# A change to a kernel

A Trainium2 kernel in Tile for eight cores. Each change is traced through the code before it is run; then its result is given, and at the end why.

## The reference

~~~python
import jax, jax.numpy as jnp
from jax import lax
import numpy as np
D_MODEL = 1024
BATCH = 1
SEQ = 1024
DEPTH = 1
CHUNK = 64
MIX_WIDTH = D_MODEL
CONV_CH = MIX_WIDTH // 2
CONV_WIDTH = 31
CONV_GROUPS = 8
HGRN_WIDTH = MIX_WIDTH - CONV_CH
HGRN_HEADS = 4
HGRN_DK = HGRN_WIDTH // HGRN_HEADS
HGRN_DV = HGRN_WIDTH // HGRN_HEADS
IN_COLS = 2 * CONV_CH + 4 * HGRN_WIDTH
D_FF = 4 * D_MODEL
RMS_EPS = 1e-6
GN_EPS = 1e-5
kernel_name = "hymba_conformer_hgrn2_adaln_block"
def _rms(x, w):
    xf = x.astype(jnp.float32)
    y = xf * lax.rsqrt(jnp.mean(xf * xf, axis=-1, keepdims=True) + RMS_EPS)
    return (y * w.astype(jnp.float32)).astype(x.dtype)
def _conv_mixer(u_val, u_gate, w_dw, b_dw, gn_gain, gn_bias):
    B, S, _ = u_val.shape
    u = u_val * jax.nn.sigmoid(u_gate)
    y = lax.conv_general_dilated(
        u, w_dw[:, None, :].astype(u.dtype), window_strides=(1,),
        padding=[(CONV_WIDTH - 1, 0)],
        dimension_numbers=("NWC", "WIO", "NWC"),
        feature_group_count=CONV_CH) + b_dw
    yf = y.astype(jnp.float32).reshape(B, S, CONV_GROUPS, CONV_CH // CONV_GROUPS)
    mu = jnp.mean(yf, axis=-1, keepdims=True)
    var = jnp.mean(jnp.square(yf - mu), axis=-1, keepdims=True)
    yf = ((yf - mu) * lax.rsqrt(var + GN_EPS)).reshape(B, S, CONV_CH)
    yf = yf * gn_gain.astype(jnp.float32) + gn_bias.astype(jnp.float32)
    return jax.nn.silu(yf).astype(u_val.dtype)
def _hgrn2(q, fl, i, g, lb, g_out):
    B, S, _ = q.shape
    N = S // CHUNK
    f32 = jnp.float32
    qf = jax.nn.silu(q.astype(f32))
    f = lb + (1.0 - lb) * jax.nn.sigmoid(fl.astype(f32))
    logf = jnp.log(f)
    k = 1.0 - f
    v = i.astype(f32)
    def to_chunks(t, d):
        return t.reshape(B, N, CHUNK, HGRN_HEADS, d).transpose(1, 0, 3, 2, 4)
    qc, kc, lc = to_chunks(qf, HGRN_DK), to_chunks(k, HGRN_DK), to_chunks(logf, HGRN_DK)
    vc = to_chunks(v, HGRN_DV)
    causal = jnp.tril(jnp.ones((CHUNK, CHUNK), dtype=bool))
    def step(state, inp):
        qb, kb, vb, lb_ = inp
        cum = jnp.cumsum(lb_, axis=2)
        diff = cum[:, :, :, None, :] - cum[:, :, None, :, :]
        decay = jnp.exp(jnp.where(causal[None, None, :, :, None], diff, -jnp.inf))
        att = jnp.einsum("bhtk,bhsk,bhtsk->bhts", qb, kb, decay)
        o = jnp.einsum("bhts,bhsv->bhtv", att, vb) + \
            jnp.einsum("bhtk,bhkv->bhtv", qb * jnp.exp(cum), state)
        last = cum[:, :, -1:, :]
        state = jnp.exp(last[:, :, 0, :])[..., None] * state + \
            jnp.einsum("bhsk,bhsv->bhkv", kb * jnp.exp(last - cum), vb)
        return state, o
    s0 = jnp.zeros((B, HGRN_HEADS, HGRN_DK, HGRN_DV), f32)
    _, oc = lax.scan(step, s0, (qc, kc, vc, lc))
    o = oc.transpose(1, 0, 3, 2, 4).reshape(B, S, HGRN_HEADS, HGRN_DV)
    o = _rms(o, g_out.reshape(HGRN_HEADS, HGRN_DV))
    o = o * jax.nn.silu(g.astype(f32).reshape(B, S, HGRN_HEADS, HGRN_DV))
    return o.reshape(B, S, HGRN_WIDTH).astype(q.dtype)
def setup_float32(seed: int = 0) -> dict:
    key = jax.random.key(0)
    ks = jax.random.split(key, 20)
    nrm = jax.random.normal
    L, D = DEPTH, D_MODEL
    return {
        "x": nrm(ks[0], (BATCH, SEQ, D), jnp.float32),
        "c": nrm(ks[1], (BATCH, D), jnp.float32),
        "w_ada": nrm(ks[2], (L, D, 6 * D), jnp.float32) * D ** -0.5,
        "b_ada": nrm(ks[3], (L, 6 * D), jnp.float32) * 0.02,
        "lb_logits": nrm(ks[4], (L + 1, HGRN_WIDTH), jnp.float32) * 0.1,
        "g_pre_mix": 1.0 + 0.02 * nrm(ks[5], (L, D), jnp.float32),
        "w_in": nrm(ks[6], (L, D, IN_COLS), jnp.float32) * D ** -0.5,
        "b_in": nrm(ks[7], (L, IN_COLS), jnp.float32) * 0.02,
        "w_dw": nrm(ks[8], (L, CONV_WIDTH, CONV_CH), jnp.float32) * CONV_WIDTH ** -0.5,
        "b_dw": nrm(ks[9], (L, CONV_CH), jnp.float32) * 0.02,
        "gn_gain": 1.0 + 0.02 * nrm(ks[10], (L, CONV_CH), jnp.float32),
        "gn_bias": nrm(ks[11], (L, CONV_CH), jnp.float32) * 0.02,
        "g_hgrn_out": 1.0 + 0.02 * nrm(ks[12], (L, HGRN_WIDTH), jnp.float32),
        "w_out": nrm(ks[13], (L, MIX_WIDTH, D), jnp.float32) * MIX_WIDTH ** -0.5,
        "g_post_mix": 1.0 + 0.02 * nrm(ks[14], (L, D), jnp.float32),
        "g_pre_ffn": 1.0 + 0.02 * nrm(ks[15], (L, D), jnp.float32),
        "w_up": nrm(ks[16], (L, D, D_FF), jnp.float32) * D ** -0.5,
        "w_down": nrm(ks[17], (L, D_FF, D), jnp.float32) * D_FF ** -0.5,
        "g_post_ffn": 1.0 + 0.02 * nrm(ks[18], (L, D), jnp.float32),
    }
def reference_float32(x, c, w_ada, b_ada, lb_logits, g_pre_mix, w_in, b_in, w_dw, b_dw, gn_gain,
              gn_bias, g_hgrn_out, w_out, g_post_mix, g_pre_ffn, w_up, w_down, g_post_ffn):
    lb_all = jnp.cumsum(jax.nn.softmax(lb_logits.astype(jnp.float32), axis=0), axis=0)
    c_act = jax.nn.silu(c)
    for l in range(DEPTH):
        mod = c_act @ w_ada[l] + b_ada[l]
        sh_m, sc_m, gt_m, sh_f, sc_f, gt_f = [m[:, None, :] for m in jnp.split(mod, 6, axis=-1)]
        h = _rms(x, g_pre_mix[l]) * (1.0 + sc_m) + sh_m
        p = h @ w_in[l] + b_in[l]
        o0 = 2 * CONV_CH
        cv = _conv_mixer(p[..., :CONV_CH], p[..., CONV_CH:o0],
                         w_dw[l], b_dw[l], gn_gain[l], gn_bias[l])
        W = HGRN_WIDTH
        hg = _hgrn2(p[..., o0:o0 + W], p[..., o0 + W:o0 + 2 * W],
                    p[..., o0 + 2 * W:o0 + 3 * W], p[..., o0 + 3 * W:o0 + 4 * W],
                    lb_all[l], g_hgrn_out[l])
        y = jnp.concatenate([cv, hg], axis=-1) @ w_out[l]
        x = x + gt_m * _rms(y, g_post_mix[l])
        h = _rms(x, g_pre_ffn[l]) * (1.0 + sc_f) + sh_f
        y = jnp.square(jax.nn.relu(h @ w_up[l])) @ w_down[l]
        x = x + gt_f * _rms(y, g_post_ffn[l])
    return x
_first_inputs = setup_float32
def setup_float32(seed=0):
    import zlib
    import numpy as np
    out = dict(_first_inputs(seed))
    spreads = {}
    factors = {'lb_logits': 8.0,
     'g_pre_mix': 4.89,
     'b_in': 4.216,
     'b_dw': 53.928,
     'gn_gain': 200.0,
     'gn_bias': 200.0,
     'g_hgrn_out': 63.8,
     'g_post_mix': 43.292,
     'g_pre_ffn': 59.916,
     'g_post_ffn': 80.921}
    for name, (base, spread) in spreads.items():
        noise = np.random.default_rng([zlib.crc32(name.encode()), seed]).standard_normal(out[name].shape)
        drawn = base * np.exp(spread * noise) if base else spread * noise
        out[name] = __import__('jax').numpy.asarray(drawn.astype(out[name].dtype))
    for name, factor in factors.items():
        out[name] = (out[name] * factor).astype(out[name].dtype)
    return out
_narrow_inputs = setup_float32
def setup_float32(seed=0):
    out = dict(_narrow_inputs(seed))
    wider = {'gn_gain': 5.5, 'gn_bias': 5.96, 'g_hgrn_out': 3.39, 'g_pre_ffn': 3.09, 'g_post_ffn': 3.58}
    for name, times in wider.items():
        mean = out[name].mean()
        out[name] = (mean + times * (out[name] - mean)).astype(out[name].dtype)
    return out
_drawn_inputs = setup_float32
def setup_float32(seed=0):
    import zlib
    import numpy as np
    out = dict(_drawn_inputs(seed))
    spreads = {}
    factors = {}
    for name, (base, spread) in spreads.items():
        noise = np.random.default_rng([zlib.crc32(name.encode()), seed]).standard_normal(out[name].shape)
        drawn = base * np.exp(spread * noise) if base else spread * noise
        out[name] = __import__('jax').numpy.asarray(drawn.astype(out[name].dtype))
    for name, factor in factors.items():
        out[name] = (out[name] * factor).astype(out[name].dtype)
    return out
def setup_inputs():
    return {k: jnp.asarray(v).astype(jnp.bfloat16) for k, v in setup_float32(0).items()}
def reference(**inputs):
    out = reference_float32(**{k: v.astype(jnp.float32) for k, v in inputs.items()})
    return jax.tree.map(lambda v: v.astype(jnp.bfloat16), out)
~~~

## The kernel

This version passes the check below. Parts that the changes do not touch are left out, as marked.

~~~python
from contextlib import ExitStack
import numpy as np
import ml_dtypes
import concourse.tile as tile
import concourse.bass as bass
from concourse import mybir
from concourse.libnrt import PhysicalAddress, get_dma_mask_from_physical, logical_to_physical_core_id
from concourse.replica_groups import get_hbm_peer
A = mybir.ActivationFunctionType
OP = mybir.AluOpType
BF = mybir.dt.bfloat16
F32 = mybir.dt.float32
U16 = mybir.dt.uint16
I32 = mybir.dt.int32
ALL = [list(range(8))]
ENG = mybir.EngineType
T = 128
H = 32
W = T + H
NB = 8
def input_shard_spec():
    every = ("core_a", "core_b", "hbm")
    return {"c": (None, every), "w_ada": (None, every, None),
            "w_up": (None, None, "hbm"), "w_down": (None, "hbm", None)}
# ... lines 25 to 35 stand in the diff
        rk[r, :, 0] = 0.0 if r == 0 else 1.0
        for j in range(8):
            rk[r, :, 1 + j] = 1.0 if j < r else 0.0
            rk[r, :, 9 + j] = 0.0 if j < r else -1e30
    rank_d = nc.inline_tensor(rk.reshape(1024, 17), name="k_rank")
    with (
        tc.sbuf_pool(name="cst", bufs=1) as cp,
# ... lines 43 to 45 left out
    ):
        def bank(name, shape=(128, 512), dt=F32):
            return psp.tile(list(shape), dt, name=name, tag="b")
        def sb(name, shape, dt=F32, tag=None):
            return cp.tile(list(shape), dt, name=name, tag=tag or name)
# ... lines 51 to 53 left out
        wa1 = sb("wa1", [128, 2048], BF)
        nc.sync.dma_start(out=wa1[:], in_=wada[:, 0:2048])
        win = ins["w_in"][0].rearrange("(k p) f -> p k f", p=128)
        COL = {"uv": 0, "ug": 512, "q": 1024, "fl": 1536, "i": 2048, "g": 2560}
# ... lines 58 to 62 left out
        mod2 = sb("mod2", [128, 8, 32])
        sall = sb("sall", [128, 8, 260], I32)
        cc1 = ctx.enter_context(tc.collective(replica_groups=ALL, shared_outs=[mod1[:], mod2[:], sall[:]], sems=3))
        wdmas = []
        SYNC = mybir.DependencyInfo(mybir.DependencyClass.Sync, mybir.DependencyReason.DATA)
        def wload(dst, src, depth=2, after=None):
            d = nc.sync.dma_start(out=dst, in_=src)
            if after is not None:
                tc.add_manual_dep(d.ins, after.ins.name, SYNC, reason="behind the exchange")
            elif len(wdmas) >= depth:
# ... lines 73 to 79 stand in the diff
        xh = sb("xh", [H, 1024], BF)
        nc.sync.dma_start(out=xh[:], in_=ins["x"][0, bass.ds((pid * 128 + 992) % 1024, H), :])
        def load_in(nm, after=None):
            t = wp.tile([128, 8, 512], BF, name="w_" + nm, tag="w")
            wload(t[:], win[:, :, COL[nm]:COL[nm] + 512], after=after)
            wt[nm] = t
        wout = ins["w_out"][0].rearrange("(k p) f -> p k f", p=128)
# ... lines 87 to 90 left out
        def pload(name, items, eng):
            t = sb(name, [128, 128], BF)
            at, rows = 0, {}
            for nm, ap in items:
                n = ap.shape[0]
                eng.dma_start(out=t[at:at + n, :], in_=ap)
                rows[nm] = (at, at + n)
                at += n
            return t, rows, at
        def pr(nm):
            return ins[nm].rearrange("o (k p) -> (o k) p", p=128)
        wdw = sb("wdw", [31, 512], BF)
        nc.gpsimd.dma_start(out=wdw[:], in_=ins["w_dw"][0])
        pack1, rows1, np1 = pload("pack1", (("b_ada", pr("b_ada")), ("g_pre_mix", pr("g_pre_mix")),
                                            ("lb", pr("lb_logits"))), nc.gpsimd)
        brow = sb("brow", [1, 3584], BF)
        nc.gpsimd.dma_start(out=brow[0:1, 0:3072], in_=ins["b_in"][:, :])
        nc.gpsimd.dma_start(out=brow[0:1, 3072:3584], in_=ins["b_dw"][:, :])
# ... lines 109 to 114 stand in the diff
        nc.vector.memset(omat[:], 1.0 / 128)
        onesm = sb("onesm", [128, 128], BF)
        nc.vector.memset(onesm[:], 1.0)
# ... lines 118 to 124 left out
        kp = sb("kp", [128, NB, 8, 64], BF, tag="kp8")
        nc.vector.memset(kp[:].rearrange("p i c t -> p (i c t)").bitcast(F32), 0.0)
# ... lines 127 to 130 left out
        cps = bank("cps", [128, 1])
        nc.tensor.matmul(cps[:], crow[0:1, :], ones_row[0:1, 0:1], start=True, stop=True)
        ce = sb("ce", [128, 1])
        nc.scalar.activation(ce[:], cps[:], A.Exp, scale=-1.0)
        nc.vector.tensor_scalar(ce[:], ce[:], 1.0, None, op0=OP.add)
# ... lines 136 to 138 left out
        def matvec(w, n, name):
            mp = bank(name, [128, n])
            for f in range(n):
                nc.tensor.matmul(mp[:, f:f + 1], w[:, f * 128:(f + 1) * 128], csil[:], start=True, stop=True)
            ms = sb(name + "_s", [128, n])
            return ms, nc.vector.tensor_copy(ms[:], mp[:])
        m1, m1i = matvec(wa1, 16, "m1")
        def gather(dst, src, i):
            cc1.remote_dma_broadcast_einops(dst[:], src[:], remote_sem=cc1.sems[i], repeat="R p f -> S p R f")
            cc1.wait_inc(cc1.sems[i], 16, acquire=[dst[:]])
        gather(mod1, m1, 0)
        pack2, rows2, np2 = pload("pack2", tuple((nm, pr(nm)) for nm in (
# ... lines 151 to 157 stand in the diff
        ups, dns, wo = [], [], []
        def load_up(j):
            t = wp.tile([128, 8, 512], BF, name=f"up{j}", tag="w")
            wload(t[:], wup[:, :, j * 512:(j + 1) * 512])
            ups.append(t)
        def load_dn(j):
            t = wp.tile([128, 4, 1024], BF, name=f"dn{j}", tag="w")
            wload(t[:], wdn[j])
            dns.append(t)
        def rstd(ssq, n, inv, eps, name):
            t = sb(name, [128, 1])
            nc.scalar.activation(t[0:n], ssq[0:n], A.Ln, bias=eps[0:n], scale=inv)
            nc.scalar.activation(t[0:n], t[0:n], A.Exp, scale=-0.5)
            return t
        junk = sb("junk", [128, 1024], BF)
        junk3 = sb("junk3", [H, 1024], BF, tag="cum")
        ssx = sb("ssx", [128, 2])
        ssh = sb("ssh", [128, 2])
        def ttr(out, a, acc):
            nc.vector.tensor_tensor_reduce(out, a, a, 1.0, 0.0, OP.mult, OP.add, acc)
        KO = (0, 4, 1, 5, 2, 6, 3, 7)
        def ttr2(a, b, acc):
            nc.vector.tensor_tensor_reduce(junk4[:], a, b, 1.0, 0.0, OP.mult, OP.add, acc)
# ... lines 181 to 187 stand in the diff
        nc.vector.tensor_tensor(ssx[:, 0:1], ssx[:, 0:1], ssx[:, 1:2], op=OP.add)
        ttr(junk3[:, 512:1024], xh[:, 512:1024], ssh[0:H, 1:2])
        rsx = rstd(ssx[:, 0:1], 128, 1.0 / 1024, eps6, "rsx")
        nc.vector.tensor_tensor(ssh[0:H, 0:1], ssh[0:H, 0:1], ssh[0:H, 1:2], op=OP.add)
        dgx = sb("dgx", [128, 128], BF)
        nc.vector.tensor_scalar(dgx[:], ident, rsx[:, 0:1], None, op0=OP.mult)
        rsh = rstd(ssh[:, 0:1], H, 1.0 / 1024, eps6, "rsh")
        dgh = sb("dgh", [H, H], BF)
        nc.vector.tensor_scalar(dgh[:], ident[0:H, 0:H], rsh[0:H, 0:1], None, op0=OP.mult)
        par = {}
        def unpack(pk, rows, n):
            pps = bank("pps", [128, n], BF)
            nc.tensor.transpose(pps[:], pk[0:n, :], ident[0:n, 0:n])
            pt = sb(f"par{n}", [128, n])
            nc.vector.tensor_copy(pt[:], pps[:])
            for nm, (x0, x1_) in rows.items():
                par[nm] = pt[:, x0:x1_]
        def P(nm, i=None):
            return par[nm] if i is None else par[nm][:, i:i + 1]
        unpack(pack1, rows1, np1)
        wdp = bank("wdp", [128, 4, 32], BF)
        for c in range(4):
            nc.tensor.transpose(wdp[:, c, 0:31], wdw[:, c * 128:(c + 1) * 128], ident[0:31, 0:31])
# ... lines 211 to 213 left out
        def build_wd(eng, c):
            for j0 in range(0, 31, 8):
                n = min(8, 31 - j0)
                if eng is nc.gpsimd:
                    eng.affine_select(out=wd[:, c, j0:j0 + n], in_=wdT16[:, c, j0:j0 + n, None].to_broadcast([128, n, 128]),
                                      compare_op=OP.is_equal, fill=0.0, base=0, pattern=[[0, n], [-1, 128]],
                                      channel_multiplier=1)
                else:
                    eng.tensor_tensor(wd[:, c, j0:j0 + n], ident[:, None, :].to_broadcast([128, n, 128]),
                                      wdT16[:, c, j0:j0 + n, None].to_broadcast([128, n, 128]), op=OP.mult)
# ... lines 224 to 230 stand in the diff
        xhp = bank("xhp", [128, 8, H])
        for k in range(8):
            nc.tensor.matmul(xhp[:, k, :], xh[:, k * 128:(k + 1) * 128], dgh[:], start=True, stop=True)
        hT = sb("hT", [128, 8, W], BF)
        def modulate():
            bsh, bsc = P("b_ada")[:, 0:8], P("b_ada")[:, 8:16]
            modv = sb("modv", [128, 16])
            nc.vector.tensor_reduce(modv[:], mod1[:].rearrange("p r f -> p f r"), mybir.AxisListType.X, OP.add)
            am = sb("am", [128, 8])
            bm = sb("bm", [128, 8])
            nc.vector.scalar_tensor_tensor(am[:], modv[:, 8:16], 1.0, bsc, op0=OP.add, op1=OP.add)
            nc.vector.tensor_tensor(am[:], am[:], P("g_pre_mix"), op=OP.mult)
            nc.vector.tensor_tensor(bm[:], modv[:, 0:8], bsh, op=OP.add)
            hh = sb("hh", [128, 8, H], F32, tag="yd0")
            nc.vector.tensor_tensor(hh[:], xhp[:], am[:, :, None].to_broadcast([128, 8, H]), op=OP.mult)
            nc.vector.tensor_tensor(hT[:, :, 0:H], hh[:], bm[:, :, None].to_broadcast([128, 8, H]), op=OP.add)
            for k in range(4):
                nc.vector.tensor_scalar(hT[:, k, H:W], xps[0][:, k, :], am[:, k:k + 1], bm[:, k:k + 1],
                                        op0=OP.mult, op1=OP.add)
            for k in range(4, 8):
                nc.scalar.activation(hT[:, k, H:W], xps[1][:, k - 4, :], A.Identity, bias=bm[:, k:k + 1],
                                     scale=am[:, k:k + 1])
        gps = [bank(f"gps{i}", [128, 2, W]) for i in range(2)]
        vps = [bank(f"vps{i}", [128, 2, W]) for i in range(2)]
        def bias_cm(nm, c, out, n, first):
            o = COL[nm] + c * 128
            nc.tensor.matmul(out, brow[0:1, o:o + 128], ones_row[0:1, 0:n], start=first, stop=False,
                             skip_group_check=True)
        def proj_cm(nm, c, out, n):
            for k in range(8):
                nc.tensor.matmul(out, wt[nm][:, k, c * 128:(c + 1) * 128], hT[:, k, W - n:W],
                                 start=False, stop=(k == 7), skip_group_check=True)
        for c in range(4):
# ... lines 264 to 281 stand in the diff
            nc.scalar.activation(e, e, A.Ln, bias=1.0)
            nc.scalar.activation(e, e, A.Exp, scale=-1.0)
        ue = [sb("ue0", [128, 2, W], F32, tag="xh"), sb("ue1", [128, 2, W])]
        u = sb("u", [128, 4, W], BF)
        fps = [bank(f"fps{i}", [128, 2, T]) for i in range(2)]
        for c in range(4):
            bias_cm("fl", c, fps[c // 2][:, c % 2, :], T, c % 2 == 0)
        for c in range(4):
            proj_cm("ug", c, gps[c // 2][:, c % 2, :], W)
            if c % 2:
                nc.scalar.activation(ue[c // 2][:], gps[c // 2][:], A.Exp, scale=-1.0)
                clampv(ue[c // 2][:], 1e18)
                lnexp(ue[c // 2][:])
        for c in range(4):
            proj_cm("uv", c, vps[c // 2][:, c % 2, :], W)
            if c % 2:
                i = c // 2
                nc.vector.tensor_tensor(u[:, 2 * i:2 * i + 2, :], vps[i][:], ue[i][:], op=OP.mult)
                nc.vector.tensor_scalar(u[:, 2 * i:2 * i + 2, 0:H], u[:, 2 * i:2 * i + 2, 0:H], rkt[:, 0:1], None,
                                        op0=OP.mult)
        fe = sb("fe", [128, 4, T], F32, tag="fe")
# ... lines 303 to 329 stand in the diff
                             start=(c % 2 == 0), stop=False, skip_group_check=True)
        def conv(c, js=range(31)):
# ... lines 332 to 399 stand in the diff
        yb, yd, ysq, yr, mps, vrs = ({} for _ in range(6))
# ... lines 401 to 416 stand in the diff
                             start=True, stop=True)
        def gn_rs(i):
# ... lines 419 to 481 stand in the diff
        nc.vector.tensor_tensor(lm[:], ldec.rearrange("p j h -> p h j"),
                                rkt[:, None, 1:9].to_broadcast([128, 4, 8]), op=OP.mult)
        for h in range(4):
            nc.vector.tensor_tensor_scan(lp[:, h, :], ones8[:], lm[:, h, :], 0.0, OP.mult, OP.add)
# ... lines 486 to 491 stand in the diff
            sj = sall[:, j, 0:256].bitcast(BF).rearrange("p (h v) -> p h v", h=4)
            if eng is nc.scalar:
                for h in range(4):
                    nc.scalar.activation(gj[:, h, :], sj[:, h, :], A.Copy, scale=lm[:, h, j:j + 1])
            else:
                eng.tensor_tensor(gj[:], sj, lm[:, :, j:j + 1].to_broadcast([128, 4, 128]), op=OP.mult)
# ... lines 498 to 506 stand in the diff
            for c in range(2):
                for i in range(NB):
                    t0 = c * 64 + 8 * i
# ... lines 510 to 552 stand in the diff
                                    compare_op=OP.is_equal, fill=0.0, base=0, pattern=[[0, 8], [-1, 128]],
                                    channel_multiplier=1)
            return dg
        def gate_rows(dg, name, tag):
            out = sb(name, [128, 1024], F32, tag=tag)
            for c in range(2):
                gp = bank(f"{name}_p{c}")
                nc.tensor.matmul(gp[:], onesm[:], dg[:, 4 * c:4 * c + 4, :].rearrange("p k f -> p (k f)"),
# ... lines 561 to 566 stand in the diff
        for i in range(2):
            for h in (2 * i, 2 * i + 1):
                nc.tensor.matmul(ops_[i][:, h % 2, :], v[:, h * 128:(h + 1) * 128], attS[:, h, :],
                                 start=(h % 2 == 0), stop=False, skip_group_check=True)
            for j in range(7):
                for h in (2 * i, 2 * i + 1):
                    nc.tensor.matmul(ops_[i][:, h % 2, :], gjt[j][:, h, :], qx[:, h, :], start=False, stop=(j == 6),
                                     skip_group_check=True)
            nc.scalar.activation(osq[:, hv[i], :], ops_[i][:], A.Square)
        for h in range(4):
            nc.vector.scalar_tensor_tensor(ge[:, h, :], ggp[:, h, :], P("g_hgrn_out", h), ge[:, h, :],
                                           op0=OP.mult, op1=OP.mult)
        y1 = [bank(f"y1{c}") for c in range(2)]
        hgT = sb("hgT", [128, 4, T], BF, tag="ab")
        def yproj(c, ks):
            for k in ks:
                src = cvT[:, k, :] if k < 4 else hgT[:, k - 4, :]
                nc.tensor.matmul(y1[c][:], src, wo[c][:, k, :], start=(k == 0), stop=(k == 7))
        yproj(0, range(2))
        oms = [bank(f"oms{i}", [128, 2, T]) for i in range(2)]
        orr = sb("orr", [128, 4, T], F32, tag="fr1")
        og = sb("og", [128, 4, T], F32, tag="lf")
        for i in range(2):
            nc.tensor.matmul(oms[i][:].rearrange("p c t -> p (c t)"), omat[:],
                             osq[:, hv[i], :].rearrange("p c t -> p (c t)"), start=True, stop=True)
            nc.scalar.activation(orr[:, hv[i], :], oms[i][:], A.Ln, bias=eps6[:])
            nc.scalar.activation(orr[:, hv[i], :], orr[:, hv[i], :], A.Exp, scale=-0.5)
            nc.vector.tensor_tensor(og[:, hv[i], :], ops_[i][:], ge[:, hv[i], :], op=OP.mult)
        for i in range(2):
            nc.vector.tensor_tensor(hgT[:, hv[i], :], og[:, hv[i], :], orr[:, hv[i], :], op=OP.mult)
# ... lines 597 to 604 left out
        tmp = sb("tmp", [128, 1024], BF, tag="cum")
        junk4 = sb("junk4", [128, 512], BF, tag="d2")
        dgt = gate_diag(1, "gtf")
        gtfp = [bank(f"gtf_p{c}") for c in range(2)]
# ... lines 609 to 613 left out
        nc.scalar.activation(junk[:, half[0]], y1[0][:], A.Square, accum_out=s2[:, 0:1])
        nc.scalar.activation(junk[:, half[0]], tmp[:, half[0]], A.Square, accum_out=s2[:, 2:3])
        ttr2(tmp[:, half[0]], xt[:, half[0]], s2[:, 4:5])
        nc.vector.tensor_tensor(tmp[:, half[1]], y1[1][:], gtm[:, half[1]], op=OP.mult)
        nc.scalar.activation(junk[:, half[1]], y1[1][:], A.Square, accum_out=s2[:, 1:2])
        nc.vector.tensor_scalar(s2[:, 0:1], s2[:, 0:1], 1.0 / 1024, 1e-6, op0=OP.mult, op1=OP.add)
        ttr2(tmp[:, half[1]], xt[:, half[1]], s2[:, 5:6])
        rm = sb("rm", [128, 1])
        nc.scalar.activation(rm[:], s2[:, 1:2], A.Ln, bias=s2[:, 0:1], scale=1.0 / 1024)
        nc.scalar.activation(rm[:], rm[:], A.Exp, scale=-0.5)
        ttr2(tmp[:, half[1]], tmp[:, half[1]], s2[:, 3:4])
        nc.vector.tensor_scalar(s2[:, 4:5], s2[:, 4:5], s2[:, 5:6], 2.0, op0=OP.add, op1=OP.mult)
        nc.vector.tensor_tensor(s2[:, 2:3], s2[:, 2:3], s2[:, 3:4], op=OP.add)
        nc.vector.scalar_tensor_tensor(s2[:, 6:7], s2[:, 2:3], rm[:, 0:1], s2[:, 4:5], op0=OP.mult, op1=OP.add)
        nc.vector.scalar_tensor_tensor(s2[:, 6:7], s2[:, 6:7], rm[:, 0:1], ssx[:, 0:1], op0=OP.mult, op1=OP.add)
# ... lines 629 to 632 left out
        nc.vector.tensor_scalar(dgf[:], ident, rf[:, 0:1], None, op0=OP.mult)
        nc.vector.tensor_scalar(dgr[:], ident, rf[:, 0:1], rm[:, 0:1], op0=OP.mult, op1=OP.mult)
        hps = [bank(f"hps{g}", [128, 4, T]) for g in range(2)]
        for n, (src, dg) in enumerate(((xt, dgf), (tmp, dgr))):
            for k in KO:
                nc.tensor.matmul(hps[k // 4][:, k % 4, :], src[:, k * 128:(k + 1) * 128], dg[:],
                                 start=(n == 0 and k % 4 == 0), stop=(n == 1), skip_group_check=True)
# ... lines 640 to 642 left out
        for k in range(4):
            nc.vector.tensor_scalar(h2[:, k, :], hps[0][:, k, :], af[:, k:k + 1], bfv[:, k:k + 1],
                                    op0=OP.mult, op1=OP.add)
            h2i = nc.scalar.activation(h2[:, k + 4, :], hps[1][:, k, :], A.Identity, bias=bfv[:, k + 4:k + 5],
                                       scale=af[:, k + 4:k + 5])
        gtf = sb("gtf", [128, 1024], F32, tag="wa1")
        for c in range(2):
            nc.scalar.activation(gtf[:, half[c]], gtfp[c][:], A.Copy)
        nc.gpsimd.tensor_tensor(x1[:], tmp[:], rm[:, 0:1].to_broadcast([128, 1024]), op=OP.mult)
        nc.gpsimd.tensor_tensor(x1[:], x1[:], xt[:], op=OP.add)
        h2p = sb("h2p", [128, 8, T], BF, tag="qe")
        yrecv = sb("yrecv", [128, 1024], BF, tag="dd")
# ... lines 655 to 670 left out
        def up(j, src, hid, name):
            p = bank(f"{name}{j}", [128, 4, T])
            for k in KO:
                for i in range(4):
                    nc.tensor.matmul(p[:, i, :], ups[j][:, k, i * 128:(i + 1) * 128], src[:, k, :],
                                     start=(k == 0 and i == 0), stop=(k == 7), skip_group_check=True)
            rl = cp.tile([128, 4, T], F32, name=f"rl{name}{j}", tag="kdif", bufs=3)
            nc.vector.tensor_scalar(rl[:], p[:], 0.0, None, op0=OP.max)
            nc.scalar.activation(hid[:, 4 * j:4 * j + 4, :], rl[:], A.Square)
# ... lines 680 to 685 left out
        yp = [bank(f"yp{c}") for c in range(2)]
        ysend = sb("ysend", [128, 1024], BF, tag="d2")
# ... lines 688 to 696 left out
        y2 = [bank(f"y2{c}") for c in range(2)]
        tmp2 = sb("tmp2", [128, 1024], F32, tag="gtm")
        for c in range(2):
# ... lines 700 to 702 left out
            nc.tensor.matmul(y2[c][:], ident, yrecv[:, half[c]], start=False, stop=True)
            nc.scalar.activation(junk[:, half[c]], y2[c][:], A.Square, accum_out=s2[:, 4 + c:5 + c])
            if c == 1:
                nc.vector.tensor_tensor(s2[:, 4:5], s2[:, 4:5], s2[:, 5:6], op=OP.add)
            nc.vector.tensor_tensor(tmp2[:, half[c]], y2[c][:], gtf[:, half[c]], op=OP.mult)
        ro = rstd(s2[:, 4:5], 128, 1.0 / 1024, eps6, "ro")
        ob = sb("ob", [128, 2, 512], BF, tag="fe")
        for c in range(2):
            nc.vector.scalar_tensor_tensor(ob[:, c, :], tmp2[:, half[c]], ro[:, 0:1], x1[:, half[c]],
                                           op0=OP.mult, op1=OP.add)
# ... lines 713 to 728 left out
~~~

## The check

Each version is built for the chip and then run in the instruction-level simulator with its race detector on. The run must end, and the outputs must be finite and agree with the reference within bounds. A version can fail by a data race, a semaphore race, a deadlock, NaN or inf, wrong values, a read of memory that it has not written, or a refusal by the build. The simulator fills memory that was never written with NaN and refuses most reads of bytes that still belong to an earlier tile. Tile gives a tile its slot at its first write; tiles of one tag take their slots in the order in which the code first writes them, while other ready work may be reordered; a deadlock over slots is found when the kernel is built.

## Change 1, to the kernel above

~~~diff
--- before.py
+++ after.py
@@ -25,11 +25,12 @@
 def kernel(tc, ins, outs):
     nc = tc.nc
     bfnp = ml_dtypes.bfloat16
-    consts = np.zeros((128, 384), np.float32)
+    consts = np.zeros((128, 512), np.float32)
     consts[:, 0:128] = np.eye(128)
     consts[0:64, 128:192] = 1.0 / 64
     consts[64:128, 192:256] = 1.0 / 64
     consts[:, 256:384] = (np.arange(128)[None, :] >= np.arange(128)[:, None])
+    consts[:, 384:512] = consts[:, 0:128] - consts[:, 128:256]
     const_d = nc.inline_tensor(consts.astype(bfnp), name="k_consts")
     rk = np.zeros((8, 128, 17), np.float32)
     for r in range(8):
@@ -73,7 +74,7 @@
                 tc.add_manual_dep(d.ins, wdmas[-depth].ins.name, SYNC, reason="bounded weight stream")
             wdmas.append(d)
             return d
-        cst = sb("cst", [128, 384], BF)
+        cst = sb("cst", [128, 512], BF)
         nc.scalar.dma_start(out=cst[:], in_=const_d[:, :])
         xt = sb("xt", [128, 1024], BF)
         nc.sync.dma_start(out=xt[:], in_=ins["x"][0, bass.ds(pid * 128, 128), :])
@@ -109,6 +110,7 @@
         ident = cst[:, 0:128]
         gmat = cst[:, 128:256]
         cmask = cst[:, 256:384].bitcast(U16)
+        cmat = cst[:, 384:512]
         ones_row = sb("ones_row", [1, W], BF)
         nc.vector.memset(ones_row[:], 1.0)
         omat = sb("omat", [128, 128], BF)
@@ -151,7 +153,7 @@
             "g_pre_ffn", "g_post_mix", "g_post_ffn", "gn_gain", "gn_bias", "g_hgrn_out")), nc.gpsimd)
         wload(wt["ug"][:, :, 0:256], win[:, :, COL["ug"]:COL["ug"] + 256], after=csil_i)
         wload(wt["ug"][:, :, 256:512], win[:, :, COL["ug"] + 256:COL["ug"] + 512], after=m1i)
-        for nm in ("uv", "fl", "i", "q", "g"):
+        for nm in ("uv", "fl", "i", "q"):
             load_in(nm)
         wa2 = wp.tile([128, 4096], BF, name="wa2", tag="w")
         wload(wa2[:], wada[:, 2048:6144])
@@ -181,7 +183,7 @@
         def warm(n):
             wps = bank("warm")
             for _ in range(n):
-                nc.tensor.matmul(wps[:, 0:384], ident, cst[:], start=True, stop=True, skip_group_check=True)
+                nc.tensor.matmul(wps[:, 0:384], ident, cst[:, 0:384], start=True, stop=True, skip_group_check=True)
         nc.scalar.activation(junk[:, 0:512], xt[:, 0:512], A.Square, accum_out=ssx[:, 0:1])
         ttr(junk[:, 512:1024], xt[:, 512:1024], ssx[:, 1:2])
         nc.scalar.activation(junk3[:, 0:512], xh[:, 0:512], A.Square, accum_out=ssh[0:H, 0:1])
@@ -224,7 +226,6 @@
         build_wd(nc.gpsimd, 0)
         build_wd(nc.gpsimd, 1)
         build_wd(nc.gpsimd, 2)
-        build_wd(nc.gpsimd, 3)
         xps = [bank(f"xps{g}", [128, 4, T]) for g in range(2)]
         for k in range(8):
             nc.tensor.matmul(xps[k // 4][:, k % 4, :], xt[:, k * 128:(k + 1) * 128], dgx[:], start=True, stop=True)
@@ -264,18 +265,22 @@
             bias_cm("ug", c, gps[c // 2][:, c % 2, :], W, c % 2 == 0)
             bias_cm("uv", c, vps[c // 2][:, c % 2, :], W, c % 2 == 0)
         modulate()
+        build_wd(nc.vector, 3)
         lbm = sb("lbm", [128, 4])
         nc.vector.tensor_tensor(lbm[:], P("lb")[:, 0:4], P("lb")[:, 4:8], op=OP.max)
         lbe = sb("lbe", [128, 2, 4])
         nc.vector.tensor_tensor(lbe[:, 0, :], P("lb")[:, 0:4], lbm[:], op=OP.subtract)
         nc.vector.tensor_tensor(lbe[:, 1, :], P("lb")[:, 4:8], lbm[:], op=OP.subtract)
+        lbl = sb("lbl", [128, 4])
+        nc.vector.tensor_copy(lbl[:], lbe[:, 1, :])
         nc.scalar.activation(lbe[:], lbe[:], A.Exp)
         nc.vector.tensor_tensor(lbm[:], lbe[:, 0, :], lbe[:, 1, :], op=OP.add)
+        lom = sb("lom", [128, 4])
+        nc.scalar.activation(lom[:], lbm[:], A.Ln)
         nc.vector.reciprocal(lbm[:], lbm[:])
         lb = sb("lb", [128, 4])
-        oml = sb("oml", [128, 4])
         nc.vector.tensor_tensor(lb[:], lbe[:, 0, :], lbm[:], op=OP.mult)
-        nc.vector.tensor_tensor(oml[:], lbe[:, 1, :], lbm[:], op=OP.mult)
+        nc.vector.tensor_tensor(lom[:], lbl[:], lom[:], op=OP.subtract)
         def clampv(e, c):
             nc.vector.tensor_scalar(e, e, c, None, op0=OP.min)
         def lnexp(e):
@@ -303,27 +308,35 @@
         lf = sb("lf", [128, 4, T], F32, tag="lf")
         fr1 = sb("fr1", [128, 4, T], F32, tag="fr1")
         cum = sb("cum", [128, 4, T])
-        kk = sb("kk", [128, 4, T], BF)
+        ck = sb("ck", [128, 4, T], F32, tag="wa1")
         kdec = sb("kdec", [128, 4, T], BF)
+        cl = sb("cl", [128, 4])
         hv = [slice(0, 2), slice(2, 4)]
-        def fl_exp(i):
-            nc.scalar.activation(fe[:, hv[i], :], fps[i][:], A.Exp, scale=-1.0)
-            clampv(fe[:, hv[i], :], 5e8)
+        def fl_max(i):
+            nc.vector.tensor_scalar(ck[:, hv[i], :], fps[i][:], -20.0, None, op0=OP.max)
         def fl_log(i):
+            nc.scalar.activation(fe[:, hv[i], :], ck[:, hv[i], :], A.Exp, scale=-1.0)
             for h in (2 * i, 2 * i + 1):
                 nc.scalar.activation(lf[:, h, :], fe[:, h, :], A.Ln, bias=1.0, scale=lb[:, h:h + 1])
             nc.scalar.activation(fr1[:, hv[i], :], fe[:, hv[i], :], A.Ln, bias=1.0)
+        def fl_cum(i):
             nc.vector.tensor_tensor(lf[:, hv[i], :], lf[:, hv[i], :], fr1[:, hv[i], :], op=OP.subtract)
-        def fl_cum(i):
+            nc.gpsimd.tensor_tensor(ck[:, hv[i], :], ck[:, hv[i], :], fr1[:, hv[i], :], op=OP.add)
             nc.vector.tensor_tensor_scan(cum[:, hv[i], :].rearrange("p h t -> p (h t)"),
                                          rmask[:, hv[i], :].rearrange("p h t -> p (h t)"),
                                          lf[:, hv[i], :].rearrange("p h t -> p (h t)"), 0.0, OP.mult, OP.add)
+            nc.vector.tensor_tensor(cl[:, hv[i]], cum[:, hv[i], T - 1], lom[:, hv[i]], op=OP.add)
+            nc.vector.tensor_tensor(ck[:, hv[i], :], ck[:, hv[i], :], cum[:, hv[i], :], op=OP.add)
+        def fl_dec(i):
+            for h in (2 * i, 2 * i + 1):
+                nc.scalar.activation(kdec[:, h, :], ck[:, h, :], A.Exp, scale=-1.0, bias=cl[:, h:h + 1])
         for c in range(4):
             proj_cm("fl", c, fps[c // 2][:, c % 2, :], T)
-        fl_exp(0)
+        fl_max(0)
         fl_log(0)
-        fl_exp(1)
+        fl_max(1)
         fl_log(1)
+        fl_cum(0)
         yps = [bank(f"yps{i}", [128, 2, T]) for i in range(2)]
         for c in range(4):
             nc.tensor.matmul(yps[c // 2][:, c % 2, :], brow[0:1, 3072 + c * 128:3200 + c * 128], ones_row[0:1, 0:T],
@@ -332,68 +345,61 @@
             for j in js:
                 nc.tensor.matmul(yps[c // 2][:, c % 2, :], wd[:, c, j, :], u[:, c, 2 + j:2 + j + T], start=False,
                                  stop=(j == 30), skip_group_check=True)
-        conv(0)
         ips = bank("ips", [128, 512])
         nc.tensor.matmul(ips[:], ones_row[0:1, 0:T], brow[0:1, COL["i"]:COL["i"] + 512], start=True, stop=False)
         for k in range(8):
             nc.tensor.matmul(ips[:], hT[:, k, H:W], wt["i"][:, k, :], start=False, stop=(k == 7))
-        fl_cum(0)
-        fl_cum(1)
-        for i in range(2):
-            nc.scalar.activation(fr1[:, hv[i], :], fr1[:, hv[i], :], A.Exp, scale=-1.0)
-            for h in (2 * i, 2 * i + 1):
-                nc.vector.scalar_tensor_tensor(kk[:, h, :], fe[:, h, :], oml[:, h:h + 1], fr1[:, h, :],
-                                               op0=OP.mult, op1=OP.mult)
-            for h in (2 * i, 2 * i + 1):
-                nc.scalar.activation(kdec[:, h, :], cum[:, h, :], A.Exp, scale=-1.0, bias=cum[:, h, T - 1:T])
-            nc.vector.tensor_tensor(kdec[:, hv[i], :], kdec[:, hv[i], :], kk[:, hv[i], :], op=OP.mult)
-        spk = sb("spk", [128, 260], I32)
-        nc.vector.tensor_copy(spk[:, 256:260].bitcast(F32), cum[:, :, T - 1])
         v = sb("v", [128, 512], BF)
         nc.scalar.activation(v[:], ips[:], A.Copy)
+        fl_dec(0)
+        fl_cum(1)
+        fl_dec(1)
+        spk = sb("spk", [128, 260], I32)
+        nc.gpsimd.tensor_copy(spk[:, 256:260].bitcast(F32), cum[:, :, T - 1])
+        conv(0)
+        conv(1, range(0, 7))
         kdp = bank("kdp", [128, 4, 128], BF)
+        kdT = sb("kdT", [128, 4, 128], BF)
         for h in range(4):
             nc.tensor.transpose(kdp[:, h, :], kdec[:, h, :], ident)
-        kdT = sb("kdT", [128, 4, 128], BF)
         nc.vector.tensor_copy(kdT[:], kdp[:])
-        conv(1, range(0, 14))
+        conv(1, range(7, 14))
         unpack(pack2, rows2, np2)
         sps = bank("sps", [128, 4, 128])
         for h in range(4):
             nc.tensor.matmul(sps[:, h, :], kdT[:, h, :], v[:, h * 128:(h + 1) * 128], start=True, stop=True)
         conv(1, range(14, 31))
-        cumc = cum[:].rearrange("p h (c t) -> p (h c) t", c=2)
+        ckc = ck[:].rearrange("p h (c t) -> p (h c) t", c=2)
         cumb = cum[:].rearrange("p h (n b) -> p (h n) b", b=8)
-        kkc = kk[:].rearrange("p h (c t) -> p (h c) t", c=2)
+        cr = sb("cr", [128, 4, 16])
+        crc = cr[:].rearrange("p h (c i) -> p (h c) i", c=2)
+        nc.vector.tensor_tensor(cr[:], cum[:].rearrange("p h (n b) -> p h n b", b=8)[:, :, :, 3],
+                                lom[:, :, None].to_broadcast([128, 4, 16]), op=OP.add)
+        cm = sb("cm", [128, 4])
+        nc.vector.tensor_tensor(cm[:], cum[:, :, 63], lom[:], op=OP.add)
         kd_ = {}
         def kdif(i):
             n = 8 * (i + 1)
             kd_[i] = cp.tile([128, 8, 64], F32, name=f"kdif{i}", tag="kdif", bufs=3)
-            nc.gpsimd.tensor_tensor(kd_[i][:, :, 0:n], cumc[:, :, 8 * i + 3:8 * i + 4].to_broadcast([128, 8, n]),
-                                    cumc[:, :, 0:n], op=OP.subtract)
+            nc.gpsimd.tensor_tensor(kd_[i][:, :, 0:n], crc[:, :, i:i + 1].to_broadcast([128, 8, n]),
+                                    ckc[:, :, 0:n], op=OP.subtract)
         def kexp(i):
             n = 8 * (i + 1)
             nc.scalar.activation(kp[:, i, :, 0:n], kd_[i][:, :, 0:n], A.Exp)
-        def kmul(i):
-            n = 8 * (i + 1)
-            nc.vector.tensor_tensor(kp[:, i, :, 0:n], kp[:, i, :, 0:n], kkc[:, :, 0:n], op=OP.mult)
         d2 = sb("d2", [128, 64, 8])
         dd = sb("dd", [128, 4, T])
         nc.vector.tensor_tensor(d2[:], cumb, cumb[:, :, 3:4].to_broadcast([128, 64, 8]), op=OP.subtract)
+        for i in range(4):
+            kdif(i)
         for i in range(3):
-            kdif(i)
             kexp(i)
-            kmul(i)
-        kdif(3)
-        kexp(3)
-        kmul(3)
         kdif(4)
-        kdif(5)
         spk_i = nc.scalar.activation(spk[:, 0:256].bitcast(BF), sps[:].rearrange("p h v -> p (h v)"), A.Copy)
         gather(sall, spk, 1)
+        load_in("g", after=spk_i)
         for c in range(2):
             t = wp.tile([128, 8, 512], BF, name=f"wo{c}", tag="w")
-            wload(t[:], wout[:, :, c * 512:(c + 1) * 512], after=spk_i if c == 0 else None)
+            wload(t[:], wout[:, :, c * 512:(c + 1) * 512])
             wo.append(t)
         load_up(0)
         cvT = sb("cvT", [128, 4, T], BF, tag="kdT")
@@ -401,16 +407,13 @@
         def gn_copy(i):
             yb[i] = sb(f"yb{i}", [128, 2, T], BF)
             nc.scalar.activation(yb[i][:], yps[i][:], A.Copy)
-        def gn_mean(i):
+        def gn_center(i):
             mps[i] = bank(f"mps{i}", [128, 2, T])
-            nc.tensor.matmul(mps[i][:].rearrange("p c t -> p (c t)"), gmat, yb[i][:].rearrange("p c t -> p (c t)"),
+            nc.tensor.matmul(mps[i][:].rearrange("p c t -> p (c t)"), cmat, yb[i][:].rearrange("p c t -> p (c t)"),
                              start=True, stop=True)
-        def gn_sub(i):
-            yd[i] = sb(f"yd{i}", [128, 2, T], F32, tag=f"yd{i}")
-            nc.vector.tensor_tensor(yd[i][:], yb[i][:], mps[i][:], op=OP.subtract)
         def gn_sq(i):
             ysq[i] = sb(f"ysq{i}", [128, 2, T], BF)
-            nc.scalar.activation(ysq[i][:], yd[i][:], A.Square)
+            nc.scalar.activation(ysq[i][:], mps[i][:], A.Square)
         def gn_var(i):
             vrs[i] = bank(f"vrs{i}", [128, 2, T])
             nc.tensor.matmul(vrs[i][:].rearrange("p c t -> p (c t)"), gmat, ysq[i][:].rearrange("p c t -> p (c t)"),
@@ -419,63 +422,69 @@
             yr[i] = sb(f"yr{i}", [128, 2, T])
             nc.scalar.activation(yr[i][:], vrs[i][:], A.Ln, bias=eps5[:])
             nc.scalar.activation(yr[i][:], yr[i][:], A.Exp, scale=-0.5)
-        def gn_aff(i):
-            nc.vector.tensor_tensor(yd[i][:], yd[i][:], yr[i][:], op=OP.mult)
+        def gn_gain(i):
+            yd[i] = sb(f"yd{i}", [128, 2, T], F32, tag=f"yd{i}")
             for c in range(2):
-                nc.vector.tensor_scalar(yd[i][:, c, :], yd[i][:, c, :], P("gn_gain", 2 * i + c),
-                                        P("gn_bias", 2 * i + c), op0=OP.mult, op1=OP.add)
-            nc.vector.tensor_scalar(yr[i][:], yd[i][:], -40.0, None, op0=OP.max)
+                nc.vector.scalar_tensor_tensor(yd[i][:, c, :], mps[i][:, c, :], P("gn_gain", 2 * i + c), yr[i][:, c, :],
+                                               op0=OP.mult, op1=OP.mult)
         def gn_silu(i):
-            nc.scalar.activation(yr[i][:], yr[i][:], A.Exp, scale=-1.0)
+            for c in range(2):
+                nc.scalar.activation(yr[i][:, c, :], yd[i][:, c, :], A.Exp, scale=-1.0,
+                                     bias=gnb[:, 2 * i + c:2 * i + c + 1])
+            clampv(yr[i][:], 1e18)
             lnexp(yr[i][:])
         def gn_out(i):
-            nc.vector.tensor_tensor(cvT[:, 2 * i:2 * i + 2, :], yd[i][:], yr[i][:], op=OP.mult)
+            for c in range(2):
+                nc.vector.scalar_tensor_tensor(cvT[:, 2 * i + c, :], yd[i][:, c, :], P("gn_bias", 2 * i + c),
+                                               yr[i][:, c, :], op0=OP.add, op1=OP.mult)
+        gnb = sb("gnb", [128, 4])
+        nc.vector.tensor_scalar(gnb[:], P("gn_bias"), -1.0, None, op0=OP.mult)
         qe = sb("qe", [128, 4, T], F32, tag="qe")
         qf = sb("qf", [128, 4, T], BF)
         qx = sb("qx", [128, 4, T], BF)
         ab = sb("ab", [128, 4, T], BF)
         q2 = sb("q2", [128, 4, T], BF)
+        m2, _ = matvec(wa2, 32, "m2")
         qps = bank("qps", [128, 4, T])
         for c in range(4):
             bias_cm("q", c, qps[:, c, :], T, c == 0)
+        kexp(3)
+        gn_copy(0)
         kexp(4)
-        kmul(4)
-        gn_copy(0)
+        kdif(5)
         kdif(6)
+        gather(mod2, m2, 2)
+        kdif(7)
+        nc.gpsimd.tensor_tensor(dd[:, :, 64:128], cum[:, :, 64:128], cum[:, :, 63:64].to_broadcast([128, 4, 64]),
+                                op=OP.subtract)
+        nc.gpsimd.tensor_tensor(dd[:, :, 0:64], cm[:, :, None].to_broadcast([128, 4, 64]), ck[:, :, 0:64],
+                                op=OP.subtract)
+        for c in range(2):
+            proj_cm("q", c, qps[:, c, :], T)
+        gn_center(0)
+        gn_sq(0)
         kexp(5)
-        kmul(5)
-        kdif(7)
-        nc.gpsimd.tensor_tensor(dd[:], cum[:], cum[:, :, 63:64].to_broadcast([128, 4, T]), op=OP.subtract)
-        nc.scalar.activation(q2[:].rearrange("p h t -> p (h t)"), d2[:].rearrange("p n b -> p (n b)"), A.Exp)
-        nc.scalar.activation(qx[:], cum[:], A.Exp)
-        for c in range(2):
-            proj_cm("q", c, qps[:, c, :], T)
-        gn_mean(0)
-        gn_sub(0)
-        gn_sq(0)
-        kexp(6)
-        kmul(6)
         for c in range(2, 4):
             proj_cm("q", c, qps[:, c, :], T)
         gn_var(0)
-        m2, _ = matvec(wa2, 32, "m2")
         nc.scalar.activation(qe[:], qps[:], A.Exp, scale=-1.0)
         clampv(qe[:], 1e18)
         gn_rs(0)
         lnexp(qe[:])
-        gather(mod2, m2, 2)
-        gn_aff(0)
+        gn_gain(0)
+        nc.scalar.activation(q2[:].rearrange("p h t -> p (h t)"), d2[:].rearrange("p n b -> p (n b)"), A.Exp)
+        kexp(6)
         kexp(7)
+        nc.scalar.activation(ab[:, :, 64:128], dd[:, :, 64:128], A.Exp)
+        nc.scalar.activation(ab[:, :, 0:64], dd[:, :, 0:64], A.Exp)
         nc.vector.tensor_tensor(qf[:], qps[:], qe[:], op=OP.mult)
         nc.vector.tensor_tensor(q2[:], q2[:], qf[:], op=OP.mult)
-        nc.scalar.activation(ab[:, :, 0:64], dd[:, :, 0:64], A.Exp, scale=-1.0)
-        nc.scalar.activation(ab[:, :, 64:128], dd[:, :, 64:128], A.Exp)
-        kmul(7)
-        nc.vector.tensor_tensor(ab[:, :, 0:64], ab[:, :, 0:64], kk[:, :, 0:64], op=OP.mult)
         nc.vector.tensor_tensor(ab[:, :, 64:128], ab[:, :, 64:128], qf[:, :, 64:128], op=OP.mult)
-        nc.vector.tensor_tensor(qx[:], qx[:], qf[:], op=OP.mult)
+        nc.scalar.activation(qx[:], cum[:], A.Exp)
         conv(2)
         conv(3)
+        gn_copy(1)
+        gn_silu(0)
         ldec = sall[:, :, 256:260].bitcast(F32)
         lm = sb("lm", [128, 4, 8])
         lp = sb("lp", [128, 4, 8])
@@ -486,6 +495,8 @@
         nc.vector.tensor_tensor(lm[:], lp[:, :, 7:8].to_broadcast([128, 4, 8]), lp[:], op=OP.subtract)
         nc.vector.tensor_tensor(lm[:], lm[:], rkt[:, None, 9:17].to_broadcast([128, 4, 8]), op=OP.add)
         nc.scalar.activation(lm[:], lm[:], A.Exp)
+        nc.vector.tensor_tensor(qx[:], qx[:], qf[:], op=OP.mult)
+        gn_out(0)
         gjt = {}
         def gscale(j, eng):
             gj = gjt[j] = cp.tile([128, 4, 128], BF, name=f"gj{j}", tag="gj", bufs=7)
@@ -498,9 +509,6 @@
         gscale(1, nc.gpsimd)
         gscale(3, nc.gpsimd)
         gscale(5, nc.gpsimd)
-        gn_silu(0)
-        gn_out(0)
-        gn_copy(1)
         gscale(0, nc.vector)
         aps_ = bank("aps", [128, 4, T])
         for h in range(4):
@@ -510,43 +518,43 @@
                     nc.tensor.matmul(aps_[c * 64:c * 64 + 64, h, t0:t0 + 8], kp[:, i, h * 2 + c, :],
                                      q2[:, h, t0:t0 + 8], start=True, stop=True)
             nc.tensor.matmul(aps_[0:64, h, 64:128], ab[:, h, 0:64], ab[:, h, 64:128], start=True, stop=True)
-        gn_mean(1)
-        gn_sub(1)
+        gn_center(1)
         gn_sq(1)
-        gscale(6, nc.scalar)
-        ggp = bank("ggp", [128, 4, T])
-        for c in range(4):
-            bias_cm("g", c, ggp[:, c, :], T, c == 0)
-        for c in range(2):
-            proj_cm("g", c, ggp[:, c, :], T)
         nc.vector.copy_predicated(attS[0:64], cmask[0:64, None, :].to_broadcast([64, 4, T]), aps_[0:64])
         nc.vector.copy_predicated(attS[64:128, :, 64:128], cmask[64:128, None, 64:128].to_broadcast([64, 4, 64]),
                                   aps_[64:128, :, 64:128])
+        ggp = bank("ggp", [128, 4, T])
+        for c in range(4):
+            bias_cm("g", c, ggp[:, c, :], T, c == 0)
+        for c in range(2):
+            proj_cm("g", c, ggp[:, c, :], T)
         gn_var(1)
         for c in range(2, 4):
             proj_cm("g", c, ggp[:, c, :], T)
+        gn_rs(1)
         gscale(2, nc.vector)
-        gn_rs(1)
-        gn_aff(1)
+        gn_gain(1)
         gscale(4, nc.vector)
+        gscale(6, nc.scalar)
+        gn_silu(1)
         ge = sb("ge", [128, 4, T], F32, tag="fe")
         nc.scalar.activation(ge[:], ggp[:], A.Exp, scale=-1.0)
         clampv(ge[:], 1e18)
-        gn_silu(1)
         lnexp(ge[:])
         gn_out(1)
         mod2v = sb("mod2v", [128, 32])
-        nc.vector.tensor_reduce(mod2v[:], mod2[:].rearrange("p r f -> p f r"), mybir.AxisListType.X, OP.add)
         mb = sb("mb", [128, 32])
-        nc.vector.tensor_tensor(mb[:], mod2v[:], P("b_ada")[:, 16:48], op=OP.add)
         ggs = sb("ggs", [128, 16])
-        nc.vector.tensor_tensor(ggs[:, 0:8], mb[:, 0:8], P("g_post_mix"), op=OP.mult)
-        nc.vector.tensor_tensor(ggs[:, 8:16], mb[:, 24:32], P("g_post_ffn"), op=OP.mult)
         gsb = sb("gsb", [128, 16], BF)
-        nc.vector.tensor_copy(gsb[:], ggs[:])
         af = sb("af", [128, 8])
-        nc.vector.scalar_tensor_tensor(af[:], mb[:, 16:24], 1.0, P("g_pre_ffn"), op0=OP.add, op1=OP.mult)
         bfv = mb[:, 8:16]
+        def modvec():
+            nc.vector.tensor_reduce(mod2v[:], mod2[:].rearrange("p r f -> p f r"), mybir.AxisListType.X, OP.add)
+            nc.vector.tensor_tensor(mb[:], mod2v[:], P("b_ada")[:, 16:48], op=OP.add)
+            nc.vector.tensor_tensor(ggs[:, 0:8], mb[:, 0:8], P("g_post_mix"), op=OP.mult)
+            nc.vector.tensor_tensor(ggs[:, 8:16], mb[:, 24:32], P("g_post_ffn"), op=OP.mult)
+            nc.vector.tensor_copy(gsb[:], ggs[:])
+            nc.vector.scalar_tensor_tensor(af[:], mb[:, 16:24], 1.0, P("g_pre_ffn"), op0=OP.add, op1=OP.mult)
         def gate_diag(i, name):
             dg = sb(name + "_d", [128, 8, 128], BF, tag="dg")
             nc.gpsimd.affine_select(out=dg[:], in_=gsb[:, 8 * i:8 * i + 8, None].to_broadcast([128, 8, 128]),
@@ -561,6 +569,7 @@
                                  start=True, stop=True)
                 nc.scalar.activation(out[:, c * 512:(c + 1) * 512], gp[:], A.Copy)
             return out
+        modvec()
         dgm = gate_diag(0, "gtm")
         ops_ = [bank(f"ops{i}", [128, 2, T]) for i in range(2)]
         osq = sb("osq", [128, 4, T], BF, tag="kdec")
~~~

### Trace

1. Hunks in order.
   - `consts`/`cst`: 384 to 512 columns; `cmat` is new at 384:512; `warm` is cut to `cst[:, 0:384]`.
   - `load_in("g")` moves behind `spk_i` (pool tag "w").
   - `build_wd(…, 3)` moves from gpsimd to vector.
   - `oml` is replaced by `lom`, with `lbl` added ([128,4] each).
   - `kk` is removed; `ck` F32 is added on tag "wa1"; `fl_max`, `fl_cum`, `fl_dec`, `cl` are new or rewritten.
   - `conv`, `ips`, `v`, `kdp` are reordered; the `spk` decay copy goes to gpsimd.
   - `kdif` reads `cr` and `ck`; `kmul` is gone; four `kdif` tiles are issued before `kexp(0)` on a tag with `bufs=3`.
   - Group norm: `gn_center`, `gn_sq`, `gn_gain`, `gn_silu`, `gn_out`, and new `gnb`.
   - `m2`, `gather(mod2, m2, 2)`, the `dd`/`ab`/`qx` work, `copy_predicated`, `gscale` and `modvec` are reordered.

2. Constants. `cmat` is `eye - gmat` half by half. For columns 0..63, rows 0..63 hold 63/64 or -1/64 and rows 64..127 hold 0; the second half mirrors this. 63/64 and 1/64 are exact in bf16. The matrix is symmetric, so `lhsT` needs no care. `const_d` and `cst` both have 512 columns, so the DMA shapes agree. The `warm` output is `wps[:, 0:384]` and its operand has 384 columns. This closes.

3. Weight slots. First writes on "w" were ug, uv, fl, i, q, g, wa2, wo0, wo1, up0; they become ug, uv, fl, i, q, wa2, g, wo0, wo1, up0. Can `g` wait on itself through `spk_i`? `spk_i` needs `sps`, which needs `kdT` and `v`, which need fl and i; none needs g. At `up0`, in code order, the unreleased tiles are q, wa2, g, wo0, wo1 and up0, the same six as before. For `wo0`, `wdmas[-2]` is wa2; for `wo1` it is g. No cycle. `wt["g"]` is set before the first `proj_cm("g", …)`.

4. `build_wd(nc.vector, 3)` takes the `else` branch: `ident` times the broadcast `wdT16`, both in SBUF from partition 0, giving the same diagonal blocks as `affine_select`. It is traced before `conv(3)`, its reader. Legal and ordered.

5. `lom`. `lbl` copies `lbe[:, 1, :]` before the in-place Exp. `lom = Ln(lbm)` reads the sum before `reciprocal` overwrites it, and Tile orders that overwrite behind the read. Then `lom = lbl - ln(sum)`, the log of the second softmax entry, i.e. log(1 - lb). Correct.

6. `ck`. With x clamped at -20, `fe = exp(-x)`, `fr1 = ln(1+fe)` and log k = lom - x - fr1. After `fl_cum`, `ck = x + fr1 + cum`, so log k - cum = lom - ck.
   - `kdec = exp(cl - ck)` with `cl = cum[T-1] + lom`: right.
   - `kdif(i) = cr - ck`, where `cr = cum[8n+3] + lom`. `cr` has 16 blocks; the view `(c i)` with c=2 gives i in 0..7 per chunk. For i=0 the reference is t=3, for i=4 t=35, for i=7 t=59: right.
   - `dd[:, :, 0:64] = cm - ck` with `cm = cum[63] + lom`, now exponentiated with scale +1: right.
   
   Gpsimd touches only `ck`, `fr1`, `cr`, `cum`, `cm`, `dd` and `spk`, all in SBUF, so the rule against PSUM holds.

7. Tag "wa1": `wa1` is 4096 B per partition, `ck` 2048 B, `gtf` 4096 B. `wa1` is last read by `matvec(wa1, …)`, before `fl_max`; `ck` is last read by `kdif(7)` and `dd`, before `gtf`. Closes. Dropping `kk` (1024 B) covers the new `cst` columns (256 B), `cr` (256 B) and the small vectors.

8. Do four `kdif` tiles on three slots deadlock? `kdif(3)` waits for the release of tile 0, hence for `kexp(0)`, which stands later in the code. `kexp(0)` is on ScalarE and needs only `kdif(0)` and the `kp` memset. Gpsimd waiting in front of `kdif(3)` does not block it, and slots go at first write. Afterwards `kdif(4)` follows `kexp(1)`; `kdif(5)`, `(6)`, `(7)` follow `kexp(2)`, `(3)`, `(4)`. No cycle.

9. PSUM banks. From `sps` on: `m2`, `qps`, `mps0`, `vrs0`, `aps`, `mps1`, `ggp`, `vrs1`. At `vrs0` the live set is `yps1`, `qps`, `mps0`, `vrs0`, plus `yps0`, `sps` and `m2` where their copies are late: at most seven. `mps0` now lives until `gn_gain(0)`, traced before `aps`. A cycle over banks does not appear. `gn_gain` has one PSUM tensor (`mps`) and `yr` in SBUF, within the one-PSUM-input limit.

10. Collectives: `sall` keeps index 1 and `mod2` index 2, each waited with 16. `m2` needs `wa2`, loaded ahead of `g`. No semaphore gains a second incrementer.

11. Group-norm arithmetic. Old: the affine result was bounded by `tensor_scalar(yr, yd, -40.0, op0=OP.max)` and only then went through `Exp, scale=-1.0`, so the exponent never exceeded 40. New: `Exp` is taken of `-yd + gnb`, i.e. of -(normalised * gain + bias), and `clampv(yr[i][:], 1e18)` comes after. Can the argument exceed fp32's limit of about 88.7? `gn_gain` is multiplied by 200, its mean staying near 200; `gn_bias` has a spread of about 0.02*200*5.96 = 24. The normalised convolution output has unit variance in each group of 64 channels, so a value of -1 gives roughly -200 and exp(200) overflows; values of -3 give exp(600). Every core has many such elements. `yr` therefore holds +inf between the Exp and the clamp.

12. Does the clamp close it? min(inf, 1e18) is 1e18; then `lnexp` gives about 1e-18 and `gn_out` a tiny finite value, so the final output would be right. The inf is nevertheless written to SBUF by the Exp instruction. The other sites that clamp after Exp (`ue`, `qe`, `ge`) act on projections: with `g_pre_mix` near 4.89 and unit-norm weight columns, these have a spread of about 6, so their extremes stay well under 88 and no inf arises there. `fl` is now bounded before its Exp. Only `gn_silu` loses a bound it needs. The Trainium skill, on ScalarE activation tables, speaks of high saturation per function and does not promise a finite result for exp beyond the fp32 range.

13. `gn_out` computes `(yd + gn_bias) * yr`, equal to the old product. `copy_predicated` still follows the `aps_` matmuls, and `modvec()` runs before `gate_diag`. Nothing else breaks.

14. Weighing: slots, banks, semaphores and algebra all close. The one fault is the certain overflow in `gn_silu`, met on every schedule in the first half `i=0`. It is a failure if the check catches infinities in intermediate values, and harmless to the final numbers otherwise. Forecast: the run stops on an inf written by the group-norm Exp.

Verdict before the run: it produces NaN or inf (chance of passing: 27 in 100).

### Result

The version produced NaN or inf.

~~~text
concourse.bass_interp.WorkerFailure: Worker process crashed during simulation: 1 (exit code 1), 2 (exit code 1), 3 (exit code 1), 4 (exit code 1), 5 (exit code 1), 6 (exit code 1), 7 (exit code 1), 8 (exit code 1)
Worker 1 raised bass_rust.NonfiniteError: dt.float32@yd0_701_set:[[256, 128], [1, 128]]_acted has 5287 nonfinite elements, 32.269287109375%
(The other workers' errors are in this exception's `raised`, and on stderr.)
~~~

## Trying a fix

Step 11 found this fault. The message's `yd0`, `[1, 128]` and `_acted` are one `c` slice of the Exp in `gn_silu(0)`: 5287 of worker 1's 16384 results, 32.27 per cent, overflow. The bound must precede the Exp and allow for `gnb`; `clampv` comes too late.

~~~diff
--- before.py
+++ after.py
@@ -430,7 +430,8 @@
         def gn_silu(i):
             for c in range(2):
-                nc.scalar.activation(yr[i][:, c, :], yd[i][:, c, :], A.Exp, scale=-1.0,
+                nc.vector.tensor_scalar(yr[i][:, c, :], yd[i][:, c, :], gnlo[:, 2 * i + c:2 * i + c + 1], None,
+                                        op0=OP.max)
+                nc.scalar.activation(yr[i][:, c, :], yr[i][:, c, :], A.Exp, scale=-1.0,
                                      bias=gnb[:, 2 * i + c:2 * i + c + 1])
-            clampv(yr[i][:], 1e18)
             lnexp(yr[i][:])
         def gn_out(i):
@@ -440,4 +441,6 @@
         gnb = sb("gnb", [128, 4])
         nc.vector.tensor_scalar(gnb[:], P("gn_bias"), -1.0, None, op0=OP.mult)
+        gnlo = sb("gnlo", [128, 4])
+        nc.vector.tensor_scalar(gnlo[:], P("gn_bias"), -1.0, -40.0, op0=OP.mult, op1=OP.add)
         qe = sb("qe", [128, 4, T], F32, tag="qe")
         qf = sb("qf", [128, 4, T], BF)
~~~

With `gnlo = -gn_bias - 40`, the Exp argument is at most 40 and its result about 2.4e17, so no infinity arises in either half, while `yd` stays unclamped for `gn_out`. The new tile takes 16 bytes per partition before padding, less than dropping `kk` freed. The build had already accepted the slots. The rest of the reordered second half has not been run, so a hidden fault there is the main risk. Chance of passing: 87 in 100.

The patched version passed the check.

The patch cures the overflow: the simulator run passed, so the bound before the Exp suffices there and nothing hidden behind the stop failed. The patched version was not run on a chip. The bias stays inside the Exp; given up is the Exp's direct start from `yd`, which now waits for a `tensor_scalar` per `c`. The same maximum could stand at the end of `gn_gain`. No run tested the other hunks alone.

## Why change 1 failed

The rule comes from the message: an activation's nonfinite result (`_acted`) stops the run, whatever a later `min` would do. Before the change, `-40.0, None, op0=OP.max` on the finished affine result protected the Exp.

Only the simulator's check objects. On a chip, by the code, `min` turns an inf into 1e18, `lnexp` yields about 1e-18, and `gn_out` stays finite (not run).

The trace in hindsight. Step 11 decided it: it set the old bound of 40 beside an unbounded argument of roughly 200 and more. Step 14 left open whether an intermediate inf counts; the message settles that it does, in the first half, as that step said.

Step 6 is wrong in one word: Gpsimd does not touch "only" the tensors listed there, since `kdif` also writes `kd_[i]`; that tile comes from `cp` in SBUF, so the step's conclusion stands. The bias spread in step 11 (0.02 × 200 × 5.96 = 23.8) holds.

Step 9 rested partly on the left-out depth of the PSUM pool, and step 3 partly on left-out lines of the weight pool. The runs support both: a deadlock over slots is found when the kernel is built, and both the failing and the patched version were built and reached the simulator. The patched version passed with the clamps of `ue`, `qe` and `ge` still behind their Exps, which supports step 12. No second fault showed.

To carry over. When a change moves a clamp from the input of an Exp to its output, bound the argument from the printed input scales: here a gain near 200 overflows fp32, and the checker stops at that instruction although the later `min` would restore a finite value.
